# One layer: two FFNs, convolution and state-space mixer, gated projection

A Trainium2 kernel in Tile, and a series of changes to it. Each change is traced through the code, then its result is given.

Activations sit with features on the 128 partitions and 264 tokens along the free dimension, 256 of a prompt and 8 single samples. `PLAN` lists the weight units in the order of use; `Weights` streams them from HBM, splits each into a rounded `hi` and a remainder `lo`, and `mm3` forms every product with a weight from three matmuls. TensorE accumulates into five `acc` and three `ps` banks, ScalarE evaluates the table functions in a fixed order kept by `after`, VectorE and GpSimd do most of the elementwise work, and DMA through DRAM tensors changes layouts or parks data. The mixer walks `IN_ORDER` column by column, and each entry brings one accumulator. Slots of tagged pools and the dependencies recorded per tile order most of the rest; `bg` holds side work that is popped between columns.

## The kernel

This version passes the check below.

~~~python
from collections import deque
from contextlib import ExitStack, nullcontext
import concourse.bass as bass
import concourse.tile as tile
from concourse import mybir
from concourse._compat import with_exitstack
from concourse.masks import make_identity
F32 = mybir.dt.float32
F32R = mybir.dt.float32r
AF = mybir.ActivationFunctionType
ALU = mybir.AluOpType
AX = mybir.AxisListType
LN_EXP = "natural_log_exp_and_others"
TABLES = {
    AF.Silu: "silu_and_others", AF.Sigmoid: "sigmoid_and_others", AF.Exp: LN_EXP, AF.Ln: LN_EXP,
}
P = 128
NP_ = 256
NS = 8
T = NP_ + NS
XSTRIDE = 576
DM = 2048
KD = DM // P
FF = 5632
KF = FF // P
CM = 8
GRP = 8
HPG = 6
NH = 48
KW = 31
EPS = 1e-6
MT_A, MT_B, MT_Z, MT_X, MT_BM, MT_CM, MT_DT = 0, 8, 16, 40, 64, 72, 80
FF_CHUNKS = [(0, 16), (16, 32), (32, 44)]
FIRST_FF, FIRST_PG = 7, 7
GLU_IN = (1, 2, 4, 6)
def _in_order():
    out = [("dt", MT_DT)]
    glu = 0
    def pair():
        nonlocal glu
        out.append(("gb", MT_B + glu))
        out.append(("ga", MT_A + glu))
        glu += 1
    for g in range(GRP):
        z = [("z", MT_Z + 3 * g + j) for j in range(3)]
        if g == 0:
            out.extend(z)
            out.append(("C", MT_CM))
        out.append(("B", MT_BM + g))
        out.append(("x", MT_X + 3 * g))
        if g in GLU_IN:
            pair()
        out.extend(("x", MT_X + 3 * g + j) for j in (1, 2))
        if g + 1 < GRP:
            out.append(("C", MT_CM + g + 1))
        if g:
            out.extend(z)
    while glu < CM:
        pair()
    return out
IN_ORDER = _in_order()
def _plan():
    plan = []
    k16 = list(range(KD))
    def ffn(i):
        gu = f"gu{i}"
        for q in range(8):
            plan.append((gu, k16[2 * q : 2 * q + 2], list(range(FIRST_FF))))
        for lo, hi in FF_CHUNKS:
            for m in range(max(2 * lo, FIRST_FF), 2 * hi):
                plan.append((gu, k16, [m]))
            for m in range(KD):
                plan.append((f"dn{i}", list(range(lo, hi)), [m]))
    ffn(1)
    for q in range(2):
        plan.append(("pp", [0, 1], list(range(8 * q, 8 * q + 8))))
    first = [m for _, m in IN_ORDER[:4]]
    for q in range(4):
        plan.append(("in", k16[4 * q : 4 * q + 4], first))
    for _, m in IN_ORDER[4:]:
        plan.append(("in", k16, [m]))
    for q in range(6):
        plan.append(("out", list(range(CM + 4 * q, CM + 4 * q + 4)), [0, 1, 2, 3]))
    for m in range(4, KD, 2):
        for q in range(3):
            plan.append(("out", list(range(CM + 8 * q, CM + 8 * q + 8)), [m, m + 1]))
    for m in range(0, KD, 2):
        plan.append(("out", list(range(CM)), [m, m + 1]))
    ffn(2)
    for q in range(8):
        plan.append(("pg", k16[2 * q : 2 * q + 2], list(range(FIRST_PG))))
    for m in range(FIRST_PG, KD):
        plan.append(("pg", k16, [m]))
    return plan
PLAN = _plan()
_COLS = {}
_off = 0
for _n, _w in (
    ("ffn1_pre", KD), ("ffn1_post", KD), ("mix_pre", KD), ("mix_post", KD),
    ("ffn2_pre", KD), ("ffn2_post", KD), ("ple_pre", KD), ("ple_post", KD),
    ("cmw", CM * KW), ("cmb", CM), ("lng", CM), ("lnb", CM),
    ("scw", 160), ("scb", 40), ("dsk", 24), ("sng", 24), ("dtb", 1), ("alog", 1),
):
    _COLS[_n] = (_off, _w)
    _off += _w
NV = _off
class Weights:
    AHEAD = 2
    def __init__(self, tc, pool, w):
        self.tc, self.pool, self.w = tc, pool, w
        self.at = 0
        self.done = []
    def load(self, between=()):
        tc, nc, i = self.tc, self.tc.nc, len(self.done)
        n = len(PLAN[i][1]) * len(PLAN[i][2])
        src = self.w[i, :, : n * P].rearrange("p (n c) -> p n c", n=n)
        tiles = []
        with nullcontext() if between else tc.high_priority(offset=1000):
            for a in range(0, n, 8):
                if a // 8 < len(between):
                    between[a // 8]()
                m = min(8, n - a)
                raw, hi, lo = (
                    self.pool.tile([P, 8, P], t, tag=tag, bufs=bufs, name=f"{tag}{i}_{a}")[:, :m, :]
                    for t, tag, bufs in ((F32, "wraw", 4), (F32R, "whi", 4), (F32R, "wlo", 4))
                )
                self.dma = nc.sync.dma_start(raw, src[:, a : a + m, :])
                self.hi = nc.scalar.copy(hi, raw).ins
                self.lo = nc.vector.tensor_tensor(out=lo, in0=raw, in1=hi.bitcast(F32), op=ALU.subtract).ins
                tiles += [(hi[:, k, :], lo[:, k, :]) for k in range(m)]
        self.done.append(tiles)
    def next(self):
        want = min(self.at + 1 + self.AHEAD, len(PLAN))
        while len(self.done) < want:
            self.load()
        tiles, self.done[self.at] = self.done[self.at], None
        self.at += 1
        return tiles
@with_exitstack
def kernel_body(ctx: ExitStack, tc: tile.TileContext, a: dict):
    nc = tc.nc
    PS = bass.MemoryType.PSUM
    cpool = ctx.enter_context(tc.tile_pool(name="cpool", bufs=1))
    xpool = ctx.enter_context(tc.tile_pool(name="xpool", bufs=32))
    wpool = ctx.enter_context(tc.tile_pool(name="wpool", bufs=4))
    apool = ctx.enter_context(tc.tile_pool(name="apool", bufs=1))
    actx = ctx.enter_context(ExitStack())
    ps = ctx.enter_context(tc.tile_pool(name="ps", bufs=3, space=PS))
    acc_ps = actx.enter_context(tc.tile_pool(name="acc_ps", bufs=5, space=PS))
    dram = ctx.enter_context(tc.tile_pool(name="dram", bufs=1, space=bass.MemoryType.DRAM))
    uid = [0]
    def nm(s):
        uid[0] += 1
        return f"{s}_{uid[0]}"
    def acc_tile():
        return acc_ps.tile([P, T], F32, tag="acc", bufs=5, name=nm("acc"))
    def ps_tile(shape):
        return ps.tile(shape, F32, tag="ps", bufs=3, name=nm("ps"))
    def tmp():
        return apool.tile([P, T], F32, tag="tmp", bufs=6, name=nm("tmp"))
    def act_tile():
        t = xpool.tile([P, XSTRIDE], F32R, tag="act", bufs=32, name=nm("act"))
        return t[:, : 2 * T].rearrange("p (i t) -> p i t", i=2)
    def ytile():
        return apool.tile([P, T], F32, tag="y", bufs=16, name=nm("y"))
    def h_tile():
        return apool.tile([P, 4, T], F32, tag="h", bufs=4, name=nm("h"))
    def rtile():
        return apool.tile([P, T], F32, tag="rr", bufs=3, name=nm("rr"))
    def V(name, i=0):
        o = _COLS[name][0] + i
        return vec[:, o : o + 1]
    def tt(out, in0, in1, op, eng=None):
        return (eng or nc.vector).tensor_tensor(out=out, in0=in0, in1=in1, op=op)
    def stt(out, in0, scalar, in1, op0, op1):
        return nc.vector.scalar_tensor_tensor(
            out=out, in0=in0, scalar=scalar, in1=in1, op0=op0, op1=op1
        )
    order = {"last": None, "set": None}
    def after(ins):
        if order["last"] is not None:
            tc.add_manual_dep(
                ins, order["last"].name,
                mybir.DependencyInfo(mybir.DependencyClass.NoSync, mybir.DependencyReason.DATA),
                reason="table order",
            )
        order["last"] = ins
    def table(name):
        if order["set"] != name:
            order["set"] = name
            after(nc.scalar.preload_act_table_set(name).ins)
    def act(out, in_, func, bias=0.0, scale=1.0):
        if func in TABLES:
            table(TABLES[func])
        i = nc.scalar.activation(out=out, in_=in_, func=func, bias=bias, scale=scale)
        if func in TABLES:
            after(i.ins)
        return i
    traced = [None]
    def mm3(acc, wt, x, first, last):
        hi, lo = wt
        nc.tensor.matmul(acc, hi, x[:, 0, :], start=first, stop=False)
        nc.tensor.matmul(acc, hi, x[:, 1, :], start=False, stop=False)
        traced[0] = nc.tensor.matmul(acc, lo, x[:, 0, :], start=False, stop=last).ins
        return traced[0]
    def split(x, gain=None):
        t = act_tile()
        if gain is None:
            nc.scalar.copy(t[:, 0, :], x)
            tt(t[:, 1, :], x, t[:, 0, :].bitcast(F32), ALU.subtract)
        else:
            act(t[:, 0, :], x, AF.Identity, scale=gain)
            stt(t[:, 1, :], x, gain, t[:, 0, :].bitcast(F32), ALU.mult, ALU.subtract)
        return t
    class SumSq:
        def __init__(self, n, tag="run", pool=None, direct=1, fast=False, eng=None, urgent=False):
            self.n, self.i, self.tag, self.pool = n, 0, tag, pool or apool
            self.eng, self.urgent = eng or nc.gpsimd, urgent
            self.direct, self.fast, self.parts = direct, fast, []
        def add(self, x):
            if self.i == 0:
                self.run = self.pool.tile([P, T], F32, tag=self.tag, bufs=1, name=nm("run"))
                act(self.run, x, AF.Square)
                self.parts.append(self.run)
                self.i = 1
            else:
                s = tmp()
                if self.i == self.n - 1 and self.fast:
                    tt(s, x, x, ALU.mult)
                else:
                    with tc.high_priority() if self.urgent and self.i == self.n - 1 else nullcontext():
                        act(s, x, AF.Square)
                self.add_plain(s)
        def add_plain(self, s):
            if self.i == 0:
                self.run = self.pool.tile([P, T], F32, tag=self.tag, bufs=1, name=nm("run"))
                nc.scalar.copy(self.run, s)
                self.parts.append(self.run)
            elif self.i < self.n - self.direct:
                tt(self.run, self.run, s, ALU.add, self.eng)
            else:
                self.parts.append(s)
            self.i += 1
        def total(self, behind=None):
            p = ps_tile([P, T])
            with tc.issue_after(behind) if behind is not None else nullcontext():
                for i, s in enumerate(self.parts):
                    nc.tensor.matmul(p, ones, s, start=i == 0, stop=i == len(self.parts) - 1)
            return p
    def rsqrt(out, x, bias=0.0, scale=1.0):
        act(out, x, AF.Ln, bias=bias, scale=scale)
        act(out, out, AF.Exp, scale=-0.5)
    def rms_scale(p, n):
        r = rtile()
        rsqrt(r, p, eps1, 1.0 / n)
        return r
    vec = cpool.tile([P, NV], F32, name="vec")
    ident = cpool.tile([P, P], F32, name="ident")
    make_identity(nc, ident)
    ones = cpool.tile([P, P], F32, name="ones")
    nc.gpsimd.memset(ones, 1.0)
    eps1 = cpool.tile([P, 1], F32, name="eps1")
    nc.gpsimd.memset(eps1, EPS)
    ws = Weights(tc, wpool, a["w"])
    h4 = [h_tile() for _ in range(4)]
    def H(k):
        return h4[k // 4][:, k % 4, :]
    bg = deque()
    def gemm_first(xs, kts, nunits, nm=4, late=None):
        accs = [ps_tile([P, T]) if m < nm - 5 else acc_tile() for m in range(nm)]
        n = 0
        per = len(kts) // nunits
        for _ in range(nunits):
            w = ws.next()
            for kk in range(per):
                for m in range(nm):
                    i = mm3(accs[m], w[nm * kk + m], xs[kts[n]], n == 0, n == len(kts) - 1)
                n += 1
                if late and n == len(kts) - 2:
                    late(i)
        return accs
    def gemm_one(xs, kts, nunits=1):
        acc = acc_tile()
        n = 0
        for _ in range(nunits):
            for wt in ws.next():
                mm3(acc, wt, xs[kts[n]], n == 0, n == len(kts) - 1)
                n += 1
        assert n == len(kts)
        return acc
    def ffn(xs, sq, done):
        r, eq = rtile(), rtile()
        def scale(behind):
            p = sq.total(behind)
            rsqrt(r, p, eps1, 1.0 / DM)
            nc.vector.tensor_scalar(
                out=eq, in0=p, scalar1=EPS / P, scalar2=EPS * EPS * DM / P, op0=ALU.mult, op1=ALU.add
            )
        mids = {}
        def gate(pg):
            g = tmp()
            tt(g, pg, r, ALU.mult)
            act(g, g, AF.Silu)
            return g
        def mid(f, g, pu):
            p = tmp()
            tt(p, g, pu, ALU.mult)
            mids[f] = split(p)
        accs = gemm_first(xs, k16, 8, FIRST_FF, scale)
        def column(m):
            return accs[m] if m < FIRST_FF else gemm_one(xs, k16)
        ys = [None] * KD
        for c, (lo, hi) in enumerate(FF_CHUNKS):
            for f in range(lo, hi):
                g = gate(column(2 * f))
                mid(f, g, column(2 * f + 1))
                if bg and f % 2 and f > 2:
                    bg.popleft()()
            for m in range(KD):
                acc = gemm_one(mids, list(range(lo, hi)))
                if bg and m % 8 == 4:
                    bg.popleft()()
                if c == 0:
                    ys[m] = ytile()
                    nc.scalar.copy(ys[m], acc)
                else:
                    with tc.high_priority() if m == KD - 1 else nullcontext():
                        tt(ys[m], ys[m], acc, ALU.add)
                if c == len(FF_CHUNKS) - 1:
                    done(m, ys[m])
            for f in range(lo, hi):
                del mids[f]
        return ys, eq
    def ffn_scale(ysq, eq):
        ysq.parts.insert(0, eq)
        rs = rtile()
        with tc.high_priority():
            rsqrt(rs, ysq.total(), scale=4.0 / DM)
        return rs
    def residual(k, y, rs, gain):
        t = tmp()
        stt(t, y, V(gain, k), rs, ALU.mult, ALU.mult)
        tt(H(k), H(k), t, ALU.add)
    k16 = list(range(KD))
    xs = []
    def load_x(k):
        if not k:
            nc.sync.dma_start(vec[:, :KD], a["vec"][:, :KD])
        nc.sync.dma_start(h4[k // 4][:, k % 4 : k % 4 + 2, :], a["x"][:, k : k + 2, :])
        xs.extend(split(H(i), V("ffn1_pre", i)) for i in (k, k + 1))
    for q in range(8):
        ws.load([lambda k=2 * q: load_x(k)])
    nc.sync.dma_start(vec[:, KD:], a["vec"][:, KD:])
    sq = SumSq(KD, eng=nc.vector)
    for k in range(KD):
        sq.add(H(k))
    shist = cpool.tile([P, 40, NS], F32, name="shist")
    vhist = cpool.tile([P, CM, NS], F32, name="vhist")
    ectx = ctx.enter_context(ExitStack())
    ep = ectx.enter_context(tc.tile_pool(name="early", bufs=1))
    def hist_ssm():
        sst = ep.tile([P, 3, 40, NS], F32, name="sst")
        with tc.issue_after(ws.dma.ins):
            nc.sync.dma_start(a["xold"], a["sst"][:, 1:])
            nc.sync.dma_start(sst, a["sst"])
        o = _COLS["scw"][0]
        scw = vec[:, o : o + 160].rearrange("p (c k) -> p c k", k=4)
        for k in range(3):
            tt(sst[:, k], sst[:, k], scw[:, :, k].unsqueeze(2).to_broadcast([P, 40, NS]), ALU.mult, nc.gpsimd)
        tt(shist, sst[:, 0], sst[:, 1], ALU.add, nc.gpsimd)
        tt(shist, shist, sst[:, 2], ALU.add, nc.gpsimd)
    def hist_mod():
        cst = ep.tile([P, KW - 1, CM, NS], F32, name="cst")
        with tc.issue_after(ws.dma.ins):
            nc.sync.dma_start(a["cold"], a["cst"][:, 1:])
            nc.sync.dma_start(cst, a["cst"])
        o = _COLS["cmw"][0]
        cmw = vec[:, o : o + CM * KW].rearrange("p (c k) -> p c k", k=KW)
        for k in range(KW - 1):
            tt(cst[:, k], cst[:, k], cmw[:, :, k].unsqueeze(2).to_broadcast([P, CM, NS]), ALU.mult, nc.gpsimd)
            if k:
                tt(cst[:, 0], cst[:, 0], cst[:, k], ALU.add, nc.gpsimd)
        nc.gpsimd.tensor_copy(vhist, cst[:, 0])
    bg.append(hist_ssm)
    bg.append(hist_mod)
    ysq, hy, yy = (SumSq(KD, f"run{i}", ep, urgent=not i) for i in range(3))
    def done1(m, y):
        ysq.add(y)
        if m == 1:
            table(LN_EXP)
        act(y, y, AF.Identity, scale=V("ffn1_post", m))
        t = ep.tile([P, T], F32, tag="hy", bufs=3, name=nm("hy"))
        tt(t, H(m), y, ALU.mult)
        hy.add_plain(t)
        yy.add(y)
    pacts = []
    def load_p():
        pt = act_tile().bitcast(F32)
        nc.sync.dma_start(pt, a["p"])
        pacts.extend(split(pt[:, k, :]) for k in range(2))
    ys, eq = ffn(xs, sq, done1)
    load_p()
    rs = ffn_scale(ysq, eq)
    q2 = tmp()
    tt(q2, yy.total(), rs, ALU.mult)
    stt(q2, hy.total(), 2.0, q2, ALU.mult, ALU.add)
    tt(q2, q2, rs, ALU.mult)
    stt(q2, eq, P / EPS, q2, ALU.mult, ALU.add)
    r = rtile()
    rsqrt(r, q2, scale=1.0 / DM)
    pproj = dram.tile([P, KD, T], F32, name="pproj")
    for q in range(2):
        w = ws.next()
        for m in range(8):
            acc = acc_tile()
            mm3(acc, w[m], pacts[0], True, False)
            mm3(acc, w[8 + m], pacts[1], False, True)
            if m % 2 == 0:
                t = act_tile().bitcast(F32)
            nc.scalar.copy(t[:, m % 2, :], acc)
            if m % 2:
                nc.sync.dma_start(pproj[:, 8 * q + m - 1 : 8 * q + m + 1, :], t)
    us = []
    for k in range(KD + 2):
        if k < KD:
            t = tmp()
            tt(t, ys[k], rs, ALU.mult, nc.gpsimd if k % 2 and k > 2 else nc.vector)
            tt(H(k), H(k), t, ALU.add, nc.gpsimd if k else nc.vector)
        if k >= 2:
            t = tmp()
            stt(t, H(k - 2), V("mix_pre", k - 2), r, ALU.mult, ALU.mult)
            us.append(split(t))
    ectx.close()
    hsave = dram.tile([P, KD, T], F32, name="hsave")
    for q in range(4):
        nc.sync.dma_start(hsave[:, 4 * q : 4 * q + 4, :], h4[q])
    mctx = ctx.enter_context(ExitStack())
    mp = mctx.enter_context(tc.tile_pool(name="mp", bufs=1))
    tri = mp.tile([P, P], F32, name="tri")
    nc.gpsimd.memset(tri, 1.0)
    nc.gpsimd.affine_select(
        out=tri, in_=tri, pattern=[[1, P]], compare_op=ALU.is_ge, fill=0.0, base=0, channel_multiplier=-1
    )
    tm = mp.tile([P, 2, 2, NH], F32, name="tm")
    acs = mp.tile([P, 2, NH], F32, name="acs")
    dte = mp.tile([P, 2, NH], F32, name="dte")
    cd = mp.tile([P, NH], F32, name="cd")
    dtp = mp.tile([P, 24, NS], F32, name="dtp")
    eap = cpool.tile([P, 24, NS], F32, name="eap")
    xds = cpool.tile([P, 24, NS], F32, name="xds")
    xos = {}
    d_dt = dram.tile([2, NH, NS], F32, name="d_dt")
    d_cs = dram.tile([NH, NP_], F32, name="d_cs")
    d_bc = dram.tile([GRP, 2, NS, P], F32, name="d_bc")
    def do_dt(acc):
        t3 = h_tile()
        xb, e, u = (t3[:NH, i, :] for i in range(3))
        act(xb, acc[:NH], AF.Identity, bias=V("dtb")[:NH])
        act(e, xb, AF.Abs)
        act(e, e, AF.Exp, scale=-1.0)
        nc.vector.tensor_scalar(out=u, in0=e, scalar1=1.0, scalar2=None, op0=ALU.add)
        ln = tmp()[:NH]
        act(ln, u, AF.Ln)
        nc.vector.tensor_scalar(out=u, in0=u, scalar1=-1.0, scalar2=1e-30, op0=ALU.add, op1=ALU.max)
        nc.vector.reciprocal(out=u, in_=u)
        stt(u, ln, 1e-30, u, ALU.max, ALU.mult)
        tt(u, u, e, ALU.mult)
        dt = e
        stt(dt, xb, 0.0, u, ALU.max, ALU.add)
        na = mp.tile([P, 1], F32, name="na")
        act(na[:NH], V("alog")[:NH], AF.Exp)
        dta = u
        nc.vector.tensor_scalar(
            out=dta, in0=dt, scalar1=na[:NH], scalar2=-1.0, op0=ALU.mult, op1=ALU.mult
        )
        nc.sync.dma_start(d_dt[0], dt[:, NP_:])
        return dt, dta
    def do_sums(dt, dta):
        pt = ps_tile([P, 2, 2, NH])
        for c in range(2):
            for i, s in ((0, dt), (1, dta)):
                nc.tensor.transpose(pt[:, c, i, :], s[:, P * c : P * c + P], ident[:NH, :NH])
        nc.scalar.copy(tm, pt)
        pf = ps_tile([P, 2, P])
        for c in range(2):
            nc.tensor.matmul(pf[:NH, c, :], tm[:, c, 1, :], tri, start=True, stop=True)
        cs = tmp()[:NH]
        nc.scalar.copy(cs[:, :NP_].rearrange("h (c l) -> h c l", c=2), pf[:NH])
        nc.sync.dma_start(d_cs, cs[:, :NP_])
        pc = ps_tile([P, 2, 2, NH])
        for c in range(2):
            nc.tensor.matmul(pc[:, 0, c, :], tri, tm[:, c, 1, :], start=True, stop=True)
            nc.tensor.matmul(pc[:, 1, c, :], ones, tm[:, c, 1, :], start=True, stop=True)
        nc.scalar.copy(acs, pc[:, 0])
        tt(dte, pc[:, 1], acs, ALU.subtract)
        nc.scalar.copy(cd, pc[:, 1, 1, :])
    def do_exps(dta):
        act(dte, dte, AF.Exp)
        act(cd, cd, AF.Exp)
        ed = mp.tile([P, NS], F32, name="ed")
        act(ed[:NH], dta[:, NP_:], AF.Exp)
        nc.sync.dma_start(d_dt[1], ed[:NH])
    def load_dt():
        for i, dst in ((0, dtp), (1, eap)):
            for q in range(2):
                nc.sync.dma_start(
                    dst[64 * q : 64 * q + 64],
                    d_dt[i].rearrange("(j q) b -> q j b", q=2)[q].partition_broadcast(64),
                )
    def xo_piece(i):
        g = i // 3 if i < 24 else (i - 24) % 8
        return g // 2, (i - 6 * (g // 2) if i < 24 else 6 + (i - 24) // 8 * 2 + g % 2)
    def xo_runs(q):
        return [((6 * q, 6), 0), ((24 + 2 * q, 2), 6), ((32 + 2 * q, 2), 8)]
    def do_conv(acc, i, out):
        q, e = xo_piece(i)
        if q not in xos:
            xos[q] = [mp.tile([P, 10, 3 + NS], F32, tag="xo", bufs=2, name=nm("xo")), 0]
        nc.scalar.copy(xos[q][0][:, e, :], acc[:, NP_ - 3 :])
        xos[q][1] += 1
        if xos[q][1] == 10:
            t = xos[q][0]
            for (lo, n), src in xo_runs(q):
                nc.sync.dma_start(a["xo"][:, lo : lo + n, :], t[:, src : src + n, :])
        act(out, acc, AF.Identity, bias=V("scb", i), scale=V("scw", 4 * i + 3))
        for d in range(1, 4):
            stt(out[:, d:NP_], acc[:, : NP_ - d], V("scw", 4 * i + 3 - d), out[:, d:NP_], ALU.mult, ALU.add)
        tt(out[:, NP_:], out[:, NP_:], shist[:, i, :], ALU.add)
        act(out, out, AF.Silu)
    outk = {}
    def keep(k, x):
        if k < CM + 16:
            outk[k] = split(x)
        else:
            outk[k] = x
    def out_tile(k):
        return tmp() if k < CM + 16 else ytile()
    vout = []
    def do_glu(i, pb, pa):
        if i < len(GLU_IN) + 2:
            v = apool.tile([P, T], F32, tag="v", bufs=2, name=nm("v"))
        else:
            v = yp.tile([P, T], F32, tag="v2", bufs=4, name=nm("v"))
        act(v, pb, AF.Exp, scale=-1.0)
        act(v, v, AF.Ln, bias=1.0)
        act(v, v, AF.Exp, scale=-1.0)
        tt(v, v, pa, ALU.mult)
        nc.sync.dma_start(a["vo"][i], v[:, NP_ - 30 :])
        o = ytile()
        vout.append(o)
        act(o, v, AF.Identity, bias=V("cmb", i), scale=V("cmw", i * KW + KW - 1))
        tt(o[:, NP_:], o[:, NP_:], vhist[:, i, :], ALU.add)
        for d in range(1, KW):
            bg.append(
                lambda d=d: stt(
                    o[:, d:NP_], v[:, : NP_ - d], V("cmw", i * KW + KW - 1 - d), o[:, d:NP_], ALU.mult, ALU.add
                )
            )
    def do_ln():
        sq = SumSq(CM, direct=0)
        for v in vout:
            sq.add_plain(v)
        p = sq.total()
        sq = SumSq(CM, direct=0)
        for v in vout:
            stt(v, p, -1.0 / (CM * P), v, ALU.mult, ALU.add)
            sq.add(v)
        r = rms_scale(sq.total(), CM * P)
        for i, v in enumerate(vout):
            tt(v, v, r, ALU.mult)
            act(v, v, AF.Silu, bias=V("lnb", i), scale=V("lng", i))
            outk[i] = split(v)
    sums = {}
    def load_sums(g):
        hs = slice(HPG * g, HPG * g + HPG)
        ab = [mp.tile([P, HPG, P], F32, tag="ab", bufs=2, name=nm("ab")) for _ in range(2)]
        for c, t in enumerate(ab):
            nc.sync.dma_start(t, d_cs[hs, P * c : P * c + P].partition_broadcast(P))
        ea = mp.tile([P, 3, P], F32, tag="ea", bufs=1, name=nm("ea"))
        for q in range(2):
            nc.sync.dma_start(
                ea[64 * q : 64 * q + 64],
                d_cs[hs, P:].rearrange("(j q) l -> q j l", q=2)[q].partition_broadcast(64),
            )
        sums[g] = ab, ea
    def decays(g):
        ab, ea = sums.pop(g)
        with tc.issue_after(ws.hi):
            for c, t in enumerate(ab):
                for h in range(HPG):
                    i = HPG * g + h
                    act(t[:, h, :], t[:, h, :], AF.Relu, bias=acs[:, c, i : i + 1], scale=-1.0)
                act(t, t, AF.Exp, scale=-1.0)
            act(ea, ea, AF.Exp)
        return ab, ea
    def to_memory(g, i, t):
        pr = ps_tile([P, P])
        nc.tensor.transpose(pr[:NS], t[:, NP_:], ident)
        rows = mp.tile([P, P], F32, tag="rows", bufs=1, name=nm("rows"))
        nc.scalar.copy(rows[:NS], pr[:NS])
        nc.sync.dma_start(d_bc[g, i], rows[:NS])
    cbcs, h0s, ychs = {}, {}, {}
    def load_cbc(g):
        cbcs[g] = mp.tile([P, NS, P], F32, tag="cbc", bufs=1, name=nm("cbc"))
        with tc.issue_after(ws.dma.ins):
            nc.sync.dma_start(cbcs[g], d_bc[g, 1].partition_broadcast(P))
    def load_state(g, j):
        h0s[g, j] = mp.tile([P, NS, P], F32, tag="h0", bufs=2, name=nm("h0"))
        with tc.issue_after(ws.dma.ins):
            nc.sync.dma_start(h0s[g, j], a["hst"][3 * g + j])
    def state_times_c(g, j):
        if not j:
            ychs[g] = mp.tile([P, 3, NS], F32, tag="ych", bufs=1, name=nm("ych"))
        h0 = h0s.pop((g, j))
        with tc.issue_after(ws.lo):
            tt(h0, h0, cbcs[g], ALU.mult)
            nc.vector.tensor_reduce(out=ychs[g][:, j, :], in_=h0, op=ALU.add, axis=AX.X)
    def decay_cb(bf, cf, ab):
        pcb = ps_tile([P, 2, P])
        for c in range(2):
            cols = slice(P * c, P * c + P)
            nc.tensor.matmul(pcb[:, c, :], bf[:, cols], cf[:, cols], start=True, stop=True)
        for c in range(2):
            cb = rtile()[:, :P]
            tt(cb, pcb[:, c, :], tri, ALU.mult)
            tt(ab[c], ab[c], cb.unsqueeze(1).to_broadcast([P, HPG, P]), ALU.mult)
    def ssd(g, bf, cf, xt, ab, ea):
        hs = slice(HPG * g, HPG * g + HPG)
        y = h_tile()[:, :3, :]
        xdt, btm = [], []
        for c in range(2):
            pt = ps_tile([P, 4, P])
            cols = slice(P * c, P * c + P)
            for j in range(3):
                nc.tensor.transpose(pt[:, j, :], xt[:, j, cols], ident)
            nc.tensor.transpose(pt[:, 3, :], bf[:, cols], ident)
            t = mp.tile([P, HPG, 64], F32, tag="xdt", bufs=2, name=nm("xdt"))
            tt(
                t, pt[:, :3, :].rearrange("p j (q d) -> p (j q) d", q=2),
                tm[:, c, 0, hs].unsqueeze(2).to_broadcast([P, HPG, 64]), ALU.mult,
            )
            xdt.append(t)
            b = rtile()[:, :P]
            nc.scalar.copy(b, pt[:, 3, :])
            btm.append(b)
        states = []
        for c in range(2):
            t = mp.tile([P, HPG, 64], F32, tag="xde", bufs=1, name=nm("xde"))
            tt(t, xdt[c], dte[:, c, hs].unsqueeze(2).to_broadcast([P, HPG, 64]), ALU.mult)
            pst = ps_tile([P, HPG, 64])
            nc.tensor.matmul(pst, btm[c], t, start=True, stop=True)
            s = mp.tile([P, HPG, 64], F32, tag="st", bufs=2, name=nm("st"))
            if c == 0:
                nc.scalar.copy(s, pst)
            else:
                tt(s, states[0], cd[:, hs].unsqueeze(2).to_broadcast([P, HPG, 64]), ALU.mult)
                tt(s, s, pst, ALU.add)
                nc.sync.dma_start(a["nsp"][g], s.rearrange("p h d -> p (h d)"))
            states.append(s)
        s0 = states[0].rearrange("p h d -> p (h d)")
        for j in range(3):
            pd = ps_tile([P, NP_])
            for c in range(2):
                for q in range(2):
                    nc.tensor.matmul(
                        pd[64 * q : 64 * q + 64, P * c : P * c + P],
                        xdt[c][:, 2 * j + q, :], ab[c][:, 2 * j + q, :], start=True, stop=True,
                    )
            stt(y[:, j, :NP_], xt[:, j, :NP_], V("dsk", 3 * g + j), pd, ALU.mult, ALU.add)
        po = ps_tile([P, 3, P])
        for j in range(3):
            nc.tensor.matmul(po[:, j, :], s0[:, P * j : P * j + P], cf[:, P:NP_], start=True, stop=True)
        tt(ea, ea, po, ALU.mult)
        tt(y[:, :, P:NP_], y[:, :, P:NP_], ea, ALU.add)
        return y
    def ssd_samples(g, bf, cf, xt, y):
        to_memory(g, 0, bf)
        js = slice(3 * g, 3 * g + 3)
        ych = ychs.pop(g)
        prod = mp.tile([P, NS], F32, tag="prod", bufs=1, name=nm("prod"))
        tt(prod, bf[:, NP_:], cf[:, NP_:], ALU.mult)
        pcs = ps_tile([P, NS])
        nc.tensor.matmul(pcs, ones, prod, start=True, stop=True)
        tt(xds[:, js, :], xt[:, :, NP_:], dtp[:, js, :], ALU.mult)
        tt(ych, ych, eap[:, js, :], ALU.mult)
        sy = mp.tile([P, 3, NS], F32, tag="sy", bufs=1, name=nm("sy"))
        tt(sy, xds[:, js, :], pcs.unsqueeze(1).to_broadcast([P, 3, NS]), ALU.mult)
        tt(ych, ych, sy, ALU.add)
        o = _COLS["dsk"][0] + 3 * g
        tt(sy, xt[:, :, NP_:], vec[:, o : o + 3].unsqueeze(2).to_broadcast([P, 3, NS]), ALU.mult)
        tt(y[:, :, NP_:], ych, sy, ALU.add)
    def gate_begin(g, y, zs):
        tt(y, y, zs, ALU.mult)
        sq = SumSq(3, direct=0, eng=nc.vector)
        for j in range(3):
            sq.add(y[:, j, :])
        return g, y, sq
    def gate_end(g, y, sq):
        t = tmp()
        rsqrt(t, sq.total(traced[0]), eps1, 1.0 / 384)
        for j in range(3):
            k = CM + 3 * g + j
            o = out_tile(k)
            stt(o, y[:, j, :], V("sng", 3 * g + j), t, ALU.mult, ALU.mult)
            keep(k, o)
    first = gemm_first(us, k16, 4)
    nglu = 0
    bcs, gated, summed = {}, [], []
    for n, (kind, m) in enumerate(IN_ORDER):
        acc = first[n] if n < 4 else gemm_one(us, k16)
        if kind == "dt":
            dt, dta = do_dt(acc)
        elif kind == "B":
            g = m - MT_BM
            bcs[g, 0] = mp.tile([P, T], F32, tag="b", bufs=2, name=nm("b"))
            do_conv(acc, m - MT_X, bcs[g, 0])
            if g:
                gated.append(gate_begin(g - 1, y, zs))
                load_sums(g)
                if g == 1:
                    load_cbc(1)
            else:
                do_sums(dt, dta)
                load_cbc(0)
            load_state(g, 0)
            load_state(g, 1)
        elif kind == "C":
            g = m - MT_CM
            bcs[g, 1] = mp.tile([P, T], F32, tag="c", bufs=2, name=nm("c"))
            do_conv(acc, m - MT_X, bcs[g, 1])
            to_memory(g, 1, bcs[g, 1])
            if 1 <= g <= 2:
                state_times_c(g - 1, 2)
                ssd_samples(g - 1, bcs[g - 1, 0], bcs[g - 1, 1], xt, y)
        elif kind == "x":
            g, j = divmod(m - MT_X, 3)
            if j == 0:
                xt = h_tile()[:, :3, :]
            if j == 1:
                if g == 0:
                    do_exps(dta)
                ab, ea = decays(g)
            do_conv(acc, m - MT_X, xt[:, j, :])
            late = 0 if g > 1 else 1
            if j >= late:
                state_times_c(g, j - late)
            if j == late:
                load_state(g, 2)
            if j == 0:
                if g:
                    gate_end(*gated.pop())
                else:
                    load_sums(0)
            if j == 1:
                decay_cb(bcs[g, 0], bcs[g, 1], ab)
                if g == 0:
                    load_dt()
            if j == 2:
                y = ssd(g, bcs[g, 0], bcs[g, 1], xt, ab, ea)
                if g > 1:
                    ssd_samples(g, bcs[g, 0], bcs[g, 1], xt, y)
        elif kind == "z":
            g, j = divmod(m - MT_Z, 3)
            if j == 0:
                zs = h_tile()[:, :3, :]
            act(zs[:, j, :], acc, AF.Silu)
            if j == 0 and 0 < g < GRP - 1:
                load_cbc(g + 1)
        elif kind == "gb":
            pb = acc
            if nglu == len(GLU_IN):
                gated.append(gate_begin(GRP - 1, y, zs))
        elif kind == "ga":
            do_glu(nglu, pb, acc)
            nglu += 1
            if nglu == len(GLU_IN) + 1:
                gate_end(*gated.pop())
                mctx.close()
                yctx = ctx.enter_context(ExitStack())
                yp = yctx.enter_context(tc.tile_pool(name="yp", bufs=1))
            if nglu == CM:
                bg.append(do_ln)
        for _ in range(4):
            if bg:
                bg.popleft()()
    for k in range(CM + 16, CM + 24):
        outk[k] = split(outk[k])
    ys = [None] * KD
    def out1(m, acc):
        ys[m] = ytile() if m < 8 else yp.tile([P, T], F32, tag="y2", bufs=8, name=nm("y2"))
        nc.scalar.copy(ys[m], acc)
        for _ in range(10):
            if bg:
                bg.popleft()()
    def gemm_pair(kts):
        accs = [acc_tile() for _ in range(2)]
        for u in range(0, len(kts), 8):
            w = ws.next()
            for m in range(2):
                for i in range(8):
                    mm3(accs[m], w[2 * i + m], outk[kts[u + i]], u + i == 0, u + i == len(kts) - 1)
        return accs
    accs = gemm_first(outk, list(range(CM, CM + 24)), 6, 4)
    for m in range(4):
        out1(m, accs[m])
    for m in range(4, KD, 2):
        accs = gemm_pair(list(range(CM, CM + 24)))
        out1(m, accs[0])
        out1(m + 1, accs[1])
    while bg:
        bg.popleft()()
    ysq = SumSq(KD, urgent=True)
    for m in range(0, KD, 2):
        accs = gemm_pair(list(range(CM)))
        if m < 8:
            h4[m // 2] = h_tile()
            with tc.issue_after(ws.dma.ins):
                nc.sync.dma_start(h4[m // 2], hsave[:, 2 * m : 2 * m + 4, :])
        for i in range(2):
            with tc.high_priority() if m + i == KD - 1 else nullcontext():
                tt(ys[m + i], ys[m + i], accs[i], ALU.add)
            ysq.add(ys[m + i])
        if m == 0:
            table(LN_EXP)
    def update_input(rs, post, pre):
        xs, sq = [], SumSq(KD, eng=nc.vector)
        for k in range(KD + 2):
            if k < KD:
                with tc.high_priority() if k < 2 else nullcontext():
                    residual(k, ys[k], rs, post)
                    xs.append(split(H(k), V(pre, k)))
            if k >= 2:
                sq.add(H(k - 2))
        return xs, sq
    with tc.high_priority():
        rs = rms_scale(ysq.total(), DM)
    xs, sq = update_input(rs, "mix_post", "ffn2_pre")
    yctx.close()
    uctx = ctx.enter_context(ExitStack())
    up = uctx.enter_context(tc.tile_pool(name="up", bufs=2))
    def update(j, bb):
        s = up.tile([P, NS, P], F32, tag="s", bufs=3, name=nm("s"))
        with tc.issue_after(ws.dma.ins):
            nc.sync.dma_start(s, a["hst"][j])
        tt(s, s, eap[:, j, :].unsqueeze(2).to_broadcast([P, NS, P]), ALU.mult, nc.gpsimd)
        for b in range(NS):
            stt(s[:, b, :], bb[:, b, :], xds[:, j, b : b + 1], s[:, b, :], ALU.mult, ALU.add)
        nc.sync.dma_start(a["nss"][j], s)
    bbs = {}
    def update_all(j):
        if j % 3 == 0:
            bbs[0] = up.tile([P, NS, P], F32, tag="bb", bufs=2, name=nm("bb"))
            with tc.issue_after(ws.dma.ins):
                nc.sync.dma_start(bbs[0], d_bc[j // 3, 0].partition_broadcast(P))
        update(j, bbs[0])
    for j in range(24):
        bg.append(lambda j=j: update_all(j))
    ysq = SumSq(KD, urgent=True)
    def done2(m, y):
        ysq.add(y)
        if m == 1:
            table(LN_EXP)
    ys, eq = ffn(xs, sq, done2)
    assert not bg
    uctx.close()
    rs = ffn_scale(ysq, eq)
    xs, sq = update_input(rs, "ffn2_post", "ple_pre")
    r = rtile()
    esq = SumSq(KD, fast=True)
    accs = gemm_first(
        xs, k16, 8, FIRST_PG, lambda behind: rsqrt(r, sq.total(behind), eps1, 1.0 / DM)
    )
    gp = ctx.enter_context(tc.tile_pool(name="gp", bufs=1))
    e4 = []
    for m in range(KD):
        if m % 4 == 0:
            e4.append(gp.tile([P, 4, T], F32, tag="e4", bufs=4, name=nm("e4")))
            with tc.issue_after(ws.dma.ins):
                nc.sync.dma_start(e4[-1], pproj[:, m : m + 4, :])
        e = e4[-1][:, m % 4, :]
        acc = accs[m] if m < FIRST_PG else gemm_one(xs, k16)
        t = tmp()
        tt(t, acc, r, ALU.mult)
        act(t, t, AF.Sigmoid)
        tt(e, e, t, ALU.mult)
        esq.add(e)
        act(e, e, AF.Identity, scale=V("ple_post", m))
    actx.close()
    tps = ctx.enter_context(tc.tile_pool(name="tps", bufs=1, space=PS))
    total = esq.total()
    sums = []
    for k in TAIL_TENSOR:
        p = tps.tile([P, T], F32, tag="sum", bufs=3, name=nm("sum"))
        tc.keep_in_program_order(nc.tensor.matmul(p, ident, H(k), start=True, stop=False))
        sums.append(p)
    rp = ps_tile([P, T])
    rs = rtile()
    act(rs, total, AF.Ln, bias=eps1, scale=1.0 / DM)
    act(rp, rs, AF.Exp, scale=-0.5)
    act(rs, rs, AF.Exp, scale=-0.5)
    def pair(t, k, n):
        return t[k // 4][:, k % 4 : k % 4 + n, :]
    def rows(r, n):
        return r.unsqueeze(1).to_broadcast([P, n, T])
    def store(k, n):
        nc.sync.dma_start(a["y"][:, k : k + n, :], pair(h4, k, n))
    for k, n in TAIL_GENERAL:
        e, h = pair(e4, k, n), pair(h4, k, n)
        tc.keep_in_program_order(tt(e, e, rows(rs, n), ALU.mult, nc.gpsimd))
        tc.keep_in_program_order(tt(h, h, e, ALU.add, nc.gpsimd))
        store(k, n)
    for k, n in TAIL_VECTOR:
        e, h = pair(e4, k, n), pair(h4, k, n)
        on_pe = [i for i in range(k, k + n) if i in TAIL_TENSOR]
        if on_pe:
            tc.keep_in_program_order(tt(e, e, rows(rp, n), ALU.mult))
            for i in on_pe:
                p = sums[TAIL_TENSOR.index(i)]
                nc.tensor.matmul(p, ident, pair(e4, i, 1)[:, 0, :], start=False, stop=True)
                nc.scalar.copy(H(i), p)
                store(i, 1)
            continue
        t = tps.tile([P, 2, 512], F32, tag="prod", bufs=1, name=nm("prod"))[:, :n, :T]
        tc.keep_in_program_order(tt(t, e, rows(rp, n), ALU.mult))
        tc.keep_in_program_order(tt(h, h, t, ALU.add))
        store(k, n)
TAIL_VECTOR = [(0, 2), (2, 1), (3, 1), (4, 2), (6, 2), (8, 2), (10, 2)]
TAIL_TENSOR = [0, 1, 2]
TAIL_GENERAL = [(12, 2), (14, 2)]
_OUTS = [
    ("y", (P, KD, T)),
    ("vo", (CM, P, KW - 1 + NS)),
    ("cold", (P, KW - 2, CM, NS)),
    ("xo", (P, 40, 3 + NS)),
    ("xold", (P, 2, 40, NS)),
    ("nsp", (GRP, P, HPG * 64)),
    ("nss", (24, P, NS, P)),
]
def _tiles(m):
    k, n = m.shape
    return m.reshape(k // P, P, n // P, P)
def _feat(v):
    return v.reshape(v.shape[0] // P, P, *v.shape[1:]).swapaxes(0, 1)
def layout(inp):
    import numpy as np
    f32 = np.float32
    g = {k: np.asarray(v)[0] for k, v in inp.items() if k not in ("x_prompt", "x_sample")}
    mats = {}
    for i in (1, 2):
        gu = np.stack([_tiles(g[f"w_ffn{i}_gate"]), _tiles(g[f"w_ffn{i}_up"])], axis=3)
        mats[f"gu{i}"] = gu.reshape(KD, P, 2 * KF, P)
        mats[f"dn{i}"] = _tiles(g[f"w_ffn{i}_down"])
    win = np.zeros((DM, 81 * P), f32)
    win[:, : 80 * P + NH] = g["w_in"]
    mats["in"] = _tiles(win)
    mats["out"] = _tiles(g["w_out"])
    mats["pp"] = _tiles(g["w_ple_proj"])
    mats["pg"] = _tiles(g["w_ple_gate"])
    w = np.zeros((len(PLAN), P, 16 * P), f32)
    for i, (name, kts, mts) in enumerate(PLAN):
        u = mats[name][kts][:, :, mts].transpose(1, 0, 2, 3)
        w[i, :, : u.shape[1] * u.shape[2] * P] = u.reshape(P, -1)
    xs = np.concatenate([np.asarray(inp["x_prompt"])[0], np.asarray(inp["x_sample"])[:, 0]], axis=0)
    ps = np.concatenate([g["p_prompt"][0], g["p_sample"][:, 0]], axis=0)
    vec = np.zeros((P, NV), f32)
    def put(name, v):
        o, n = _COLS[name]
        vec[: v.shape[0], o : o + n] = v.reshape(v.shape[0], n)
    for n in ("ffn1_pre", "ffn1_post", "mix_pre", "mix_post", "ffn2_pre", "ffn2_post", "ple_pre", "ple_post"):
        put(n, _feat(g[f"norm_{n}"]))
    put("cmw", _feat(g["conv_mod_w"].T))
    put("cmb", _feat(g["conv_mod_b"]))
    put("lng", _feat(g["conv_mod_ln_g"]))
    put("lnb", _feat(g["conv_mod_ln_b"]))
    put("scw", _feat(g["ssm_conv_w"].T))
    put("scb", _feat(g["ssm_conv_b"]))
    put("dsk", _feat(np.repeat(g["d_skip"], 64)))
    put("sng", _feat(g["ssm_norm_g"]))
    put("dtb", g["dt_bias"][:, None])
    put("alog", g["a_log"][:, None])
    st = g["state_ssm"]
    arrays = {
        "w": w,
        "x": _feat(xs.T),
        "p": _feat(ps.T),
        "vec": vec,
        "cst": g["state_conv_mod"].reshape(NS, KW - 1, CM, P).transpose(3, 1, 2, 0),
        "sst": g["state_ssm_conv"].reshape(NS, 3, 40, P).transpose(3, 1, 2, 0),
        "hst": st.reshape(NS, 24, P, P).transpose(1, 2, 0, 3),
    }
    return {k: np.ascontiguousarray(v) for k, v in arrays.items()}
def build(arrays):
    import concourse.bacc as bacc
    nc = bacc.Bacc("TRN2", target_bir_lowering=False, num_devices=1)
    aps = {}
    for name, v in arrays.items():
        aps[name] = nc.dram_tensor(f"in_{name}", v.shape, mybir.dt.from_np(v.dtype), kind="ExternalInput").ap()
    for name, shape in _OUTS:
        aps[name] = nc.dram_tensor(f"out_{name}", shape, F32, kind="ExternalOutput").ap()
    with tile.TileContext(nc, schedule_with_timeline_sim=True) as tc:
        kernel_body(tc, aps)
    return nc
def collect(o):
    import numpy as np
    y = o["y"].transpose(2, 1, 0).reshape(T, DM)
    vo = o["vo"].transpose(2, 0, 1).reshape(KW - 1 + NS, CM * P)
    cold = o["cold"].transpose(3, 1, 2, 0).reshape(NS, KW - 2, CM * P)
    xo = o["xo"].transpose(2, 1, 0).reshape(3 + NS, 40 * P)
    xold = o["xold"].transpose(3, 1, 2, 0).reshape(NS, 2, 40 * P)
    nsp = o["nsp"].reshape(GRP, P, HPG, 64).transpose(0, 2, 3, 1).reshape(NH, 64, P)
    nss = o["nss"].transpose(2, 0, 1, 3).reshape(NS, NH, 64, P)
    c = np.ascontiguousarray
    return (
        c(y[None, :NP_]),
        c(y[NP_:, None]),
        c(vo[None, None, : KW - 1]),
        c(xo[None, None, :3]),
        c(nsp[None, None]),
        c(np.concatenate([cold, vo[KW - 1 :, None]], axis=1)[None]),
        c(np.concatenate([xold, xo[3:, None]], axis=1)[None]),
        c(nss[None]),
    )
def kernel(**inputs):
    from concourse.bass_utils import run_bass_kernel_spmd
    arrays = layout(inputs)
    nc = build(arrays)
    r = run_bass_kernel_spmd(nc, [{f"in_{k}": v for k, v in arrays.items()}], core_ids=[0])
    return collect({n: r.results[0][f"out_{n}"] for n, _ in _OUTS})
~~~

## The check

Each version is built for the chip and then run in the instruction-level simulator with its race detector on. The run must end, and the outputs must be finite and agree with the reference within bounds. A version can fail by a data race (a PSUM bank conflict among them), a semaphore race, a deadlock, NaN or inf, wrong values, a read of memory that it has not written, or a refusal by the build. The simulator fills memory that was never written with NaN and refuses most reads of bytes that still belong to an earlier tile. Tile gives a tile its slot at its first write; tiles of one tag take their slots in the order in which the code first writes them, while other ready work may be reordered; a deadlock over slots is found when the kernel is built.

## Change 1, to the kernel above

~~~diff
--- before.py
+++ after.py
@@ -640,9 +640,17 @@
                 tm[:, c, 0, hs].unsqueeze(2).to_broadcast([P, HPG, 64]), ALU.mult,
             )
             xdt.append(t)
-            b = rtile()[:, :P]
+            b = mp.tile([P, P], F32, tag="btm", bufs=1, name=nm("btm"))
             nc.scalar.copy(b, pt[:, 3, :])
             btm.append(b)
+        pcb = ps_tile([P, 2, P])
+        for c in range(2):
+            cols = slice(P * c, P * c + P)
+            nc.tensor.matmul(pcb[:, c, :], bf[:, cols], cf[:, cols], start=True, stop=True)
+        for c in range(2):
+            cb = mp.tile([P, P], F32, tag="cb", bufs=1, name=nm("cb"))
+            tt(cb, pcb[:, c, :], tri, ALU.mult)
+            tt(ab[c], ab[c], cb.unsqueeze(1).to_broadcast([P, HPG, P]), ALU.mult)
         states = []
         for c in range(2):
             t = mp.tile([P, HPG, 64], F32, tag="xde", bufs=1, name=nm("xde"))
@@ -653,7 +661,7 @@
             if c == 0:
                 nc.scalar.copy(s, pst)
             else:
-                tt(s, states[0], cd[:, hs].unsqueeze(2).to_broadcast([P, HPG, 64]), ALU.mult)
+                tt(s, states[0], cd[:, hs].unsqueeze(2).to_broadcast([P, HPG, 64]), ALU.mult, nc.gpsimd)
                 tt(s, s, pst, ALU.add)
                 nc.sync.dma_start(a["nsp"][g], s.rearrange("p h d -> p (h d)"))
             states.append(s)
~~~

The change gives `ssd` its own `btm` and `cb` tiles of one buffer each, adds the `pcb` product and its multiply into `ab` there, and moves one state multiply to `nc.gpsimd`. Two things are to be checked: whether the second `btm` tile can take its slot without waiting on work that waits on it, and whether each `ab` tile is multiplied by the masked product exactly once per group.

The first `btm` tile is last read by the `pst` matmul of `c == 0`. That matmul needs `btm[0]`, `xde` and a `ps` slot: the second `pt` and `pcb` hold two of the three, and the first `pt` is already drained. Nothing there needs the second `btm`, so the slot passes on.

`decay_cb(bcs[g, 0], bcs[g, 1], ab)` still runs at `j == 1`, and the new loop in `ssd` multiplies both `ab` tiles again at `j == 2`. The product enters squared, a wrong value. That shows only in a run, whereas pool space is given at the build.

`btm` and `cb` add 2 x 512 bytes per partition to `mp`. Its other tiles, rounded up to 32 bytes, take 36,576, with `h0` 8,192, `ab` 6,144 and `cbc` 4,096 the largest; the sum is 37,600. Open beside it are `cpool` 6,752, `xpool` 73,728, `wpool` 49,152 and `apool` 46,464, together 176,096. The Trainium skill's page "SBUF — State Buffer" leaves 224 - 16 = 208 KiB, or 212,992. At most 36,896 bytes remain, too few for `mp`.

Verdict: the build refuses it.

Result: the version was refused by the build.

~~~text
ValueError: Not enough space for pool "mp" with 36.71875 kb per partition, max_allocated=0 in MemoryType.SB. There was 35.875 kb per partition left
  Pool allocated at kernel.py:438
  line 1034, in kernel: nc = build(arrays)
  line 1009, in build: kernel_body(tc, aps)
~~~

## Change 2, to the kernel above

~~~diff
--- before.py
+++ after.py
@@ -267,7 +267,7 @@
         return h4[k // 4][:, k % 4, :]
     bg = deque()
     def gemm_first(xs, kts, nunits, nm=4, late=None):
-        accs = [ps_tile([P, T]) if m < nm - 5 else acc_tile() for m in range(nm)]
+        accs = [acc_tile() if m < 5 else ps_tile([P, T]) for m in range(nm)]
         n = 0
         per = len(kts) // nunits
         for _ in range(nunits):
~~~

The change makes `gemm_first` put its first five accumulators in `acc` tiles and any further ones in `ps` tiles, where the `ps` tiles came first before. Two things are to be checked: whether the tile of `sq.total` finds a `ps` slot while the last two accumulators hold theirs, and whether `gemm_one` can take `acc` slots in the order in which the columns are consumed.

`FIRST_FF` and `FIRST_PG` are 7, so columns 0 to 4 take the five `acc` slots and columns 5 and 6 take two of the three `ps` slots. `late(i)` calls `sq.total(behind)` after 14 of the 16 `kts`, and its `p` is the third `ps` tile. The matmuls into `p` read `ones` and `parts`, never an accumulator. `rsqrt`, and in `ffn` the `eq` instruction, read `p` and free it. No further `ps_tile` is called until all columns are consumed, so three slots serve three tiles.

`column(7)` is the first `gemm_one` in `ffn`, and its `acc_tile` is the sixth of that `ffn`. It waits for column 0, which `tt(g, pg, r, ALU.mult)` frees; `r` comes from `p` and from no later column. Column 8 follows column 1, and so on to column 11 behind column 4. The last loop frees its columns the same way with `tt(t, acc, r, ALU.mult)`.

Calls with `nm` 4 keep four `acc` tiles: `m < 5` is always true there, and `m < -1` was never true.

Verdict: it passes the check.

Result: the version passed the check.

## Change 3, on top of change 2

~~~diff
--- before.py
+++ after.py
@@ -31,10 +31,10 @@
 EPS = 1e-6
 MT_A, MT_B, MT_Z, MT_X, MT_BM, MT_CM, MT_DT = 0, 8, 16, 40, 64, 72, 80
 FF_CHUNKS = [(0, 16), (16, 32), (32, 44)]
-FIRST_FF, FIRST_PG = 7, 7
+FIRST_FF, FIRST_IN, FIRST_PG = 7, 8, 7
 GLU_IN = (1, 2, 4, 6)
 def _in_order():
-    out = [("dt", MT_DT)]
+    out = []
     glu = 0
     def pair():
         nonlocal glu
@@ -45,6 +45,7 @@
         z = [("z", MT_Z + 3 * g + j) for j in range(3)]
         if g == 0:
             out.extend(z)
+            out.append(("dt", MT_DT))
             out.append(("C", MT_CM))
         out.append(("B", MT_BM + g))
         out.append(("x", MT_X + 3 * g))
@@ -74,10 +75,10 @@
     ffn(1)
     for q in range(2):
         plan.append(("pp", [0, 1], list(range(8 * q, 8 * q + 8))))
-    first = [m for _, m in IN_ORDER[:4]]
-    for q in range(4):
-        plan.append(("in", k16[4 * q : 4 * q + 4], first))
-    for _, m in IN_ORDER[4:]:
+    first = [m for _, m in IN_ORDER[:FIRST_IN]]
+    for q in range(8):
+        plan.append(("in", k16[2 * q : 2 * q + 2], first))
+    for _, m in IN_ORDER[FIRST_IN:]:
         plan.append(("in", k16, [m]))
     for q in range(6):
         plan.append(("out", list(range(CM + 4 * q, CM + 4 * q + 4)), [0, 1, 2, 3]))
@@ -110,7 +111,7 @@
         self.tc, self.pool, self.w = tc, pool, w
         self.at = 0
         self.done = []
-    def load(self, between=()):
+    def load(self, between=(), keep=lambda ins: ins):
         tc, nc, i = self.tc, self.tc.nc, len(self.done)
         n = len(PLAN[i][1]) * len(PLAN[i][2])
         src = self.w[i, :, : n * P].rearrange("p (n c) -> p n c", n=n)
@@ -126,12 +127,14 @@
                 )
                 self.dma = nc.sync.dma_start(raw, src[:, a : a + m, :])
                 self.hi = nc.scalar.copy(hi, raw).ins
-                self.lo = nc.vector.tensor_tensor(out=lo, in0=raw, in1=hi.bitcast(F32), op=ALU.subtract).ins
+                self.lo = keep(
+                    nc.vector.tensor_tensor(out=lo, in0=raw, in1=hi.bitcast(F32), op=ALU.subtract)
+                ).ins
                 tiles += [(hi[:, k, :], lo[:, k, :]) for k in range(m)]
         self.done.append(tiles)
-    def next(self):
+    def next(self, fill=True):
         want = min(self.at + 1 + self.AHEAD, len(PLAN))
-        while len(self.done) < want:
+        while fill and len(self.done) < want:
             self.load()
         tiles, self.done[self.at] = self.done[self.at], None
         self.at += 1
@@ -203,11 +206,11 @@
         nc.tensor.matmul(acc, hi, x[:, 1, :], start=False, stop=False)
         traced[0] = nc.tensor.matmul(acc, lo, x[:, 0, :], start=False, stop=last).ins
         return traced[0]
-    def split(x, gain=None):
+    def split(x, gain=None, keep=lambda ins: ins):
         t = act_tile()
         if gain is None:
             nc.scalar.copy(t[:, 0, :], x)
-            tt(t[:, 1, :], x, t[:, 0, :].bitcast(F32), ALU.subtract)
+            keep(tt(t[:, 1, :], x, t[:, 0, :].bitcast(F32), ALU.subtract))
         else:
             act(t[:, 0, :], x, AF.Identity, scale=gain)
             stt(t[:, 1, :], x, gain, t[:, 0, :].bitcast(F32), ALU.mult, ALU.subtract)
@@ -401,35 +404,44 @@
     ys, eq = ffn(xs, sq, done1)
     load_p()
     rs = ffn_scale(ysq, eq)
-    q2 = tmp()
-    tt(q2, yy.total(), rs, ALU.mult)
-    stt(q2, hy.total(), 2.0, q2, ALU.mult, ALU.add)
-    tt(q2, q2, rs, ALU.mult)
-    stt(q2, eq, P / EPS, q2, ALU.mult, ALU.add)
-    r = rtile()
-    rsqrt(r, q2, scale=1.0 / DM)
+    keep_order = tc.keep_in_program_order
+    q2, r = tmp(), rtile()
+    with tc.high_priority():
+        pyy, phy = yy.total(), hy.total()
+        keep_order(tt(q2, pyy, rs, ALU.mult))
+        keep_order(stt(q2, phy, 2.0, q2, ALU.mult, ALU.add))
+        keep_order(tt(q2, q2, rs, ALU.mult))
+        keep_order(stt(q2, eq, P / EPS, q2, ALU.mult, ALU.add))
+        act(r, q2, AF.Ln, scale=1.0 / DM)
+        rdone = act(r, r, AF.Exp, scale=-0.5).ins
+    us = []
+    def update_h(k):
+        t = tmp()
+        keep_order(tt(t, ys[k], rs, ALU.mult))
+        keep_order(tt(H(k), H(k), t, ALU.add))
+    def make_u(k):
+        if k:
+            update_h(k)
+        t = tmp()
+        keep_order(stt(t, H(k), V("mix_pre", k), r, ALU.mult, ALU.mult))
+        us.append(split(t, keep=keep_order))
+    update_h(0)
+    with tc.issue_after(rdone):
+        ws.load([lambda: make_u(0), lambda: make_u(1)], keep_order)
     pproj = dram.tile([P, KD, T], F32, name="pproj")
     for q in range(2):
-        w = ws.next()
+        w = ws.next(fill=False)
         for m in range(8):
             acc = acc_tile()
             mm3(acc, w[m], pacts[0], True, False)
             mm3(acc, w[8 + m], pacts[1], False, True)
             if m % 2 == 0:
-                t = act_tile().bitcast(F32)
+                t = ep.tile([P, 2, T], F32, tag="pp", bufs=4, name=nm("pp"))
             nc.scalar.copy(t[:, m % 2, :], acc)
             if m % 2:
                 nc.sync.dma_start(pproj[:, 8 * q + m - 1 : 8 * q + m + 1, :], t)
-    us = []
-    for k in range(KD + 2):
-        if k < KD:
-            t = tmp()
-            tt(t, ys[k], rs, ALU.mult, nc.gpsimd if k % 2 and k > 2 else nc.vector)
-            tt(H(k), H(k), t, ALU.add, nc.gpsimd if k else nc.vector)
-        if k >= 2:
-            t = tmp()
-            stt(t, H(k - 2), V("mix_pre", k - 2), r, ALU.mult, ALU.mult)
-            us.append(split(t))
+    for q in range(1, 8):
+        ws.load([lambda k=2 * q: make_u(k), lambda k=2 * q + 1: make_u(k)], keep_order)
     ectx.close()
     hsave = dram.tile([P, KD, T], F32, name="hsave")
     for q in range(4):
@@ -703,11 +715,11 @@
             o = out_tile(k)
             stt(o, y[:, j, :], V("sng", 3 * g + j), t, ALU.mult, ALU.mult)
             keep(k, o)
-    first = gemm_first(us, k16, 4)
+    first = gemm_first(us, k16, 8, FIRST_IN)
     nglu = 0
     bcs, gated, summed = {}, [], []
     for n, (kind, m) in enumerate(IN_ORDER):
-        acc = first[n] if n < 4 else gemm_one(us, k16)
+        acc = first[n] if n < FIRST_IN else gemm_one(us, k16)
         if kind == "dt":
             dt, dta = do_dt(acc)
         elif kind == "B":
~~~

The change widens the first input-projection pass to eight columns in eight units, moves `dt` behind `z`, and interleaves weight loads with `make_u` under kept program order. Two things are to be checked: whether no kept Vector instruction waits for a `wlo` or other slot that only a later kept one can free, and whether `to_memory` and `do_sums` obtain `ps` slots once eight accumulators fill PSUM.

The two `pp` units fill all four `wlo` slots, so the kept subtraction of the first input chunk waits for the `pp` matmuls. Those read `pacts` and weights whose subtractions are not kept. `nc.scalar.copy(t[:, m % 2, :], acc)` drains them into tag `pp`, four slots freed by DMA and outside the first-write order of `act`, where `us` stands. No kept instruction lies on that path. Input chunk `k` from 4 on needs the slot of chunk `k - 4`, freed by matmuls on `us[k - 4]`, which `make_u` made earlier in the kept order. In `act`, 16 `us`, 12 `mids`, `pt` and two `pacts` make 31 of 32.

Columns 5 to 7, `B` and two `x`, hold the three `ps` slots; `pr` of `to_memory` is the fourth tile. `do_conv` reads `B` with one copy, one `AF.Identity` and three `stt`, none needing `ps`. Its slot serves `pr`, freed by the copy to `rows`, then `pt`, `pf` and `pc`. The `x` columns free theirs likewise: the closing `AF.Silu`, which has a place in the table order, reads `out`, not the accumulator.

Verdict: it passes the check.

Result: the version passed the check.

## Change 4, on top of change 3

~~~diff
--- before.py
+++ after.py
@@ -270,7 +270,7 @@
         return h4[k // 4][:, k % 4, :]
     bg = deque()
     def gemm_first(xs, kts, nunits, nm=4, late=None):
-        accs = [acc_tile() if m < 5 else ps_tile([P, T]) for m in range(nm)]
+        accs = [ps_tile([P, T]) if m < nm - 5 else acc_tile() for m in range(nm)]
         n = 0
         per = len(kts) // nunits
         for _ in range(nunits):
~~~

The change makes `gemm_first` place its first `nm - 5` accumulators in `ps` tiles and the remaining ones in `acc` tiles. Two things are to be checked: whether the three `z` columns release their `ps` slots without depending on a later `ps_tile`, and whether the `dt`, `C`, `B` and `x` columns release the five `acc` slots without depending on a later `gemm_one`.

With `nm` 8, `nm - 5` is 3, so the first entries of `IN_ORDER`, the three `z` columns, hold the three `ps` slots. Each is read only by `act(zs[:, j, :], acc, AF.Silu)`. That needs `zs`, an `h` tile whose slot `h4[0]` leaves once it is stored to `hsave`, and a turn in the table order behind the `AF.Exp` that made `r`. No later `ps_tile` stands among these. `pr` and then `pt`, `pf` and `pc` come fourth to seventh and take the freed slots.

`dt`, `C`, `B` and two `x` columns hold the five `acc` slots; the next `acc_tile` belongs to entry 8. `do_dt` reads its column once, by `act(xb, acc[:NH], AF.Identity, bias=V("dtb")[:NH])`. `do_conv` reads by a copy, an `AF.Identity` and three `stt`, into `xo`, `c`, `b` or `xt`. None reads a later column, so entries 8 to 12 get the five slots.

With `nm` 7, columns 0 and 1 wait for `r`; `r` comes from `p`, which has the third `ps` slot. With `nm` 4 all tiles are `acc`.

Verdict: it passes the check.

Result: the version passed the check.

## Change 5, on top of change 3

~~~diff
--- before.py
+++ after.py
@@ -34,7 +34,7 @@
 FIRST_FF, FIRST_IN, FIRST_PG = 7, 8, 7
 GLU_IN = (1, 2, 4, 6)
 def _in_order():
-    out = []
+    out = [("dt", MT_DT)]
     glu = 0
     def pair():
         nonlocal glu
@@ -45,7 +45,6 @@
         z = [("z", MT_Z + 3 * g + j) for j in range(3)]
         if g == 0:
             out.extend(z)
-            out.append(("dt", MT_DT))
             out.append(("C", MT_CM))
         out.append(("B", MT_BM + g))
         out.append(("x", MT_X + 3 * g))
@@ -118,15 +117,15 @@
         tiles = []
         with nullcontext() if between else tc.high_priority(offset=1000):
             for a in range(0, n, 8):
-                if a // 8 < len(between):
-                    between[a // 8]()
+                behind = between[a // 8]() if a // 8 < len(between) else None
                 m = min(8, n - a)
                 raw, hi, lo = (
                     self.pool.tile([P, 8, P], t, tag=tag, bufs=bufs, name=f"{tag}{i}_{a}")[:, :m, :]
                     for t, tag, bufs in ((F32, "wraw", 4), (F32R, "whi", 4), (F32R, "wlo", 4))
                 )
                 self.dma = nc.sync.dma_start(raw, src[:, a : a + m, :])
-                self.hi = nc.scalar.copy(hi, raw).ins
+                with nullcontext() if behind is None else tc.issue_after(behind):
+                    self.hi = nc.scalar.copy(hi, raw).ins
                 self.lo = keep(
                     nc.vector.tensor_tensor(out=lo, in0=raw, in1=hi.bitcast(F32), op=ALU.subtract)
                 ).ins
@@ -209,7 +208,7 @@
     def split(x, gain=None, keep=lambda ins: ins):
         t = act_tile()
         if gain is None:
-            nc.scalar.copy(t[:, 0, :], x)
+            order["copy"] = nc.scalar.copy(t[:, 0, :], x).ins
             keep(tt(t[:, 1, :], x, t[:, 0, :].bitcast(F32), ALU.subtract))
         else:
             act(t[:, 0, :], x, AF.Identity, scale=gain)
@@ -269,8 +268,8 @@
     def H(k):
         return h4[k // 4][:, k % 4, :]
     bg = deque()
-    def gemm_first(xs, kts, nunits, nm=4, late=None):
-        accs = [acc_tile() if m < 5 else ps_tile([P, T]) for m in range(nm)]
+    def gemm_first(xs, kts, nunits, nm=4, late=None, aside=(5, 6)):
+        accs = [ps_tile([P, T]) if m in aside else acc_tile() for m in range(nm)]
         n = 0
         per = len(kts) // nunits
         for _ in range(nunits):
@@ -425,9 +424,11 @@
         t = tmp()
         keep_order(stt(t, H(k), V("mix_pre", k), r, ALU.mult, ALU.mult))
         us.append(split(t, keep=keep_order))
+        rounded.append(order["copy"])
+        return rounded[-2]
+    rounded = [rdone]
     update_h(0)
-    with tc.issue_after(rdone):
-        ws.load([lambda: make_u(0), lambda: make_u(1)], keep_order)
+    ws.load([lambda: make_u(0), lambda: make_u(1)], keep_order)
     pproj = dram.tile([P, KD, T], F32, name="pproj")
     for q in range(2):
         w = ws.next(fill=False)
@@ -482,11 +483,14 @@
         na = mp.tile([P, 1], F32, name="na")
         act(na[:NH], V("alog")[:NH], AF.Exp)
         dta = u
-        nc.vector.tensor_scalar(
+        i = nc.vector.tensor_scalar(
             out=dta, in0=dt, scalar1=na[:NH], scalar2=-1.0, op0=ALU.mult, op1=ALU.mult
         )
         nc.sync.dma_start(d_dt[0], dt[:, NP_:])
-        return dt, dta
+        ed = mp.tile([P, NS], F32, name="ed")
+        act(ed[:NH], dta[:, NP_:], AF.Exp)
+        nc.sync.dma_start(d_dt[1], ed[:NH])
+        return dt, dta, i.ins
     def do_sums(dt, dta):
         pt = ps_tile([P, 2, 2, NH])
         for c in range(2):
@@ -506,12 +510,9 @@
         nc.scalar.copy(acs, pc[:, 0])
         tt(dte, pc[:, 1], acs, ALU.subtract)
         nc.scalar.copy(cd, pc[:, 1, 1, :])
-    def do_exps(dta):
+    def do_exps():
         act(dte, dte, AF.Exp)
         act(cd, cd, AF.Exp)
-        ed = mp.tile([P, NS], F32, name="ed")
-        act(ed[:NH], dta[:, NP_:], AF.Exp)
-        nc.sync.dma_start(d_dt[1], ed[:NH])
     def load_dt():
         for i, dst in ((0, dtp), (1, eap)):
             for q in range(2):
@@ -715,13 +716,15 @@
             o = out_tile(k)
             stt(o, y[:, j, :], V("sng", 3 * g + j), t, ALU.mult, ALU.mult)
             keep(k, o)
-    first = gemm_first(us, k16, 8, FIRST_IN)
+    first = gemm_first(us, k16, 8, FIRST_IN, aside=(1, 2, 3))
     nglu = 0
     bcs, gated, summed = {}, [], []
     for n, (kind, m) in enumerate(IN_ORDER):
         acc = first[n] if n < FIRST_IN else gemm_one(us, k16)
         if kind == "dt":
-            dt, dta = do_dt(acc)
+            dt, dta, made = do_dt(acc)
+            do_sums(dt, dta)
+            load_sums(0)
         elif kind == "B":
             g = m - MT_BM
             bcs[g, 0] = mp.tile([P, T], F32, tag="b", bufs=2, name=nm("b"))
@@ -732,7 +735,6 @@
                 if g == 1:
                     load_cbc(1)
             else:
-                do_sums(dt, dta)
                 load_cbc(0)
             load_state(g, 0)
             load_state(g, 1)
@@ -741,6 +743,11 @@
             bcs[g, 1] = mp.tile([P, T], F32, tag="c", bufs=2, name=nm("c"))
             do_conv(acc, m - MT_X, bcs[g, 1])
             to_memory(g, 1, bcs[g, 1])
+            if g == 1:
+                do_exps()
+                ab, ea = decays(0)
+                decay_cb(bcs[0, 0], bcs[0, 1], ab)
+                y = ssd(0, bcs[0, 0], bcs[0, 1], xt, ab, ea)
             if 1 <= g <= 2:
                 state_times_c(g - 1, 2)
                 ssd_samples(g - 1, bcs[g - 1, 0], bcs[g - 1, 1], xt, y)
@@ -748,11 +755,10 @@
             g, j = divmod(m - MT_X, 3)
             if j == 0:
                 xt = h_tile()[:, :3, :]
-            if j == 1:
-                if g == 0:
-                    do_exps(dta)
+            if j == 1 and g:
                 ab, ea = decays(g)
-            do_conv(acc, m - MT_X, xt[:, j, :])
+            with tc.issue_after(made) if n < FIRST_IN else nullcontext():
+                do_conv(acc, m - MT_X, xt[:, j, :])
             late = 0 if g > 1 else 1
             if j >= late:
                 state_times_c(g, j - late)
@@ -762,12 +768,10 @@
                 if g:
                     gate_end(*gated.pop())
                 else:
-                    load_sums(0)
-            if j == 1:
+                    load_dt()
+            if j == 1 and g:
                 decay_cb(bcs[g, 0], bcs[g, 1], ab)
-                if g == 0:
-                    load_dt()
-            if j == 2:
+            if j == 2 and g:
                 y = ssd(g, bcs[g, 0], bcs[g, 1], xt, ab, ea)
                 if g > 1:
                     ssd_samples(g, bcs[g, 0], bcs[g, 1], xt, y)
~~~

The change puts `dt` first again, selects `ps` columns by `aside`, runs `do_sums` right after `do_dt`, moves group 0's `ssd` to the next `C` column, and reorders some copies. Two things are to be checked: whether the `z` accumulators free their `ps` slots without waiting on `do_sums`, and whether group 0's `ab`, `xt` and `y` are complete and still held when `ssd` and its followers use them.

`aside=(1, 2, 3)` puts the `z` columns into the three `ps` slots, so `pt` of `do_sums`, written at entry 0, is the fourth tile and waits for one of them. Each is read only by `act(zs[:, j, :], acc, AF.Silu)`. `zs` takes the `h` slot after `t3`. In the table order that `AF.Silu` stands behind `act(ed[:NH], dta[:, NP_:], AF.Exp)`, which needs no accumulator but the `dt` column in `acc`. `do_sums` has no table function, so the `z` slots come free and `pt`, `pf` and `pc` follow.

`do_conv` fills `xt` at entries 6, 7 and 8; `ssd` reads it at entry 9, and `xt` is renewed at entry 11. `load_sums(0)` fills `ab` at entry 0, `decays(0)` and `decay_cb` each treat it once at entry 9 before `ssd`, and `load_sums(1)` stands at entry 10. `ssd` writes the prompt columns of `y`, and `ssd_samples` the rest, from `ych` slices made at entries 7, 8 and 9 and from `dtp` and `eap` loaded at entry 6 out of both `d_dt` halves. `gate_begin` reads the whole `y` at entry 10.

The `hi` copies follow `rounded[-2]`, which is `rdone` or the `split` copy of the `make_u` before; the kept instructions that feed it stand earlier in the kept order.

Verdict: it passes the check.

Result: the version passed the check.
